# A change to a kernel

A Trainium2 kernel in raw Bass. Each change is traced through the code before it is run; then its result is given, and at the end why.

## The inputs

From the reference program:

~~~python
D_MODEL = 2048
BATCH = 1
SEQ = 256
DEPTH = 1
CHUNK = 64
Q_BLOCK = 128
ROPE_THETA = 10000.0
EPS = 1e-6
MIX_WIDTH = D_MODEL
HEAD_DIM = 128
A_WIDTH = MIX_WIDTH // 2
B_WIDTH = MIX_WIDTH - A_WIDTH
A_HEADS = A_WIDTH // HEAD_DIM
B_HEADS = B_WIDTH // HEAD_DIM
IDX_HEADS = 16
IDX_DIM = 64
TOPK_MAX = 256
SPLITS = (A_WIDTH, A_WIDTH, A_WIDTH, A_WIDTH, IDX_HEADS * IDX_DIM, IDX_DIM, IDX_HEADS,
          B_WIDTH, B_WIDTH, B_WIDTH, B_WIDTH)
N_IN = sum(SPLITS)
DEPTH_2 = 2
N_A = DEPTH_2 // 2
N_B = DEPTH_2 - N_A
POOL_WINDOWS = (2, 4, 8, 16)
N_POOL_GROUPS = len(POOL_WINDOWS)
POOL_GROUP = D_MODEL // N_POOL_GROUPS
N_DIFF_HEADS = D_MODEL // 256
DIFF_HEAD_DIM = D_MODEL // N_DIFF_HEADS // 2
V_HEAD_DIM = 2 * DIFF_HEAD_DIM
ROT_DIM = DIFF_HEAD_DIM // 4
ROPE_THETA_2 = 500000.0
D_FF = -(-8 * D_MODEL // (3 * 256)) * 256
_drawn_inputs = setup_inputs
def setup_inputs(seed=0):
    out = dict(first_inputs(seed))
    for name, value in second_inputs(seed + 1).items():
        if name != "x":
            out[name + "_2"] = value
    return out
def setup_inputs(seed=0):
    import zlib
    import numpy as np
    out = dict(_drawn_inputs(seed))
    spreads = {}
    factors = {'norm_g': 6.629,
     'q_norm_g': 8.0,
     'k_norm_g': 8.0,
     'idx_k_norm_g': 8.0,
     'hgrn_lb_logits': 8.0,
     'hgrn_norm_g': 27.035,
     'lambda_k1_2': 200.0,
     'lambda_k2_2': 200.0,
     'norm_mix_pre_2': 8.0,
     'norm_mix_post_2': 8.0,
     'norm_ffn_pre_2': 6.196,
     'norm_ffn_post_2': 8.0,
     'pool_scale_2': 6.328,
     'kv_norm_2': 8.0,
     'subln_gain_2': 38.973,
     'lambda_q1_2': 8.0}
    for name, (base, spread) in spreads.items():
        noise = np.random.default_rng([zlib.crc32(name.encode()), seed]).standard_normal(out[name].shape)
        drawn = base * np.exp(spread * noise) if base else spread * noise
        out[name] = jnp.asarray(drawn.astype(out[name].dtype))
    for name, factor in factors.items():
        out[name] = (out[name] * factor).astype(out[name].dtype)
    return out
~~~

## The kernel

This version passes the check below. Parts that the changes do not touch are left out, as marked.

~~~python
import numpy as np
import concourse.bass as bass
from concourse import mybir
F32 = mybir.dt.float32
F32R = mybir.dt.float32r
I32 = mybir.dt.int32
ALU = mybir.AluOpType
ACT = mybir.ActivationFunctionType
AX = mybir.AxisListType
P = 128
D = 2048
KT = D // P
T = 256
TT = T // P
HALF = 512
GW = 2 * HALF
# ... lines 17 to 24 left out
FT = FF // P
FG = FF // HALF
# ... lines 27 to 77 left out
def plan(stages):
    slab, bank_uses, used = 0, [0] * 4, [0] * RAW
    last = {("raw", r): -RAW + r for r in range(RAW)} | {("split", r): -CREDIT + r for r in range(CREDIT)}
    for st in stages:
        st.slab0, st.bank0, st.raw0 = slab, list(bank_uses), list(used)
        st.raw_per_group = [sum(1 for s in range(st.slabs) if s % RAW == r) for r in range(RAW)]
# ... lines 84 to 87 left out
        st.back = {}
        for kind, slots in (("raw", RAW), ("split", st.split_slots)):
            for g in range(st.groups):
                for s in range(st.slabs):
# ... lines 92 to 94 left out
                    st.back[kind, s] = min(back, st.back.get((kind, s), back))
# ... lines 96 to 100 left out
def build(nc, t_in, out):
# ... lines 102 to 106 left out
    def sem(name):
        sems[name] = nc.alloc_semaphore(name)
        return sems[name]
# ... lines 110 to 117 left out
    x = at("x", [P, TT, D], X0)
# ... lines 119 to 130 left out
    m_a = at("m_a", [P, TT, D], A0 + 16)
    gain_a = at("gain_a", [P, D], A0)
# ... lines 133 to 160 left out
    gate = at("gate", [P, D], G0 + 79)
    ang = at("ang", [P, 4, TT * 96], G0 + 79)
    mod_row = at("mod_row", [P, 4 * SEG], G0 + 48)
    m_g = at("m_g", [P, TT, D], G0)
    gain_g = at("gain_g", [P, D], G0 + 16)
    pscale = at("pscale", [P, D], G0 + 24)
    xn = at("xn", [P, TT, D], G0 + 32)
    bands = at("bands", [P, len(POOL_W), TT, T], G0 + 48)
    kv = at("kv", [P, 4, TT, GW], G0)
    q2 = at("q2", [P, TT, D], G0 + 48)
# ... lines 171 to 175 left out
    o2 = at("o2", [P, TT, D], G0 + 64)
# ... lines 177 to 183 left out
    gated = at("gated", [P, TT, HALF], S0 + 1)
    ik2 = at("ik2", [P, TT, P], S0 + 1)
    pstat = at("pstat", [P, 5, 32], S0 + 2)
    stats = at("stats", [P, 256], S0 + 5)
    c_split2 = at("c_split2", [P, KT, 2], S0 + 6, F32R)
    c_hi, c_lo = c_split2[:, :, 0], c_split2[:, :, 1]
    ones = stats[:, 250:251]
# ... lines 191 to 194 left out
    rstd, c_col, lb_col = stats[:, 12:14], at("c_col", [P, KT], S0 + 6.3125), at("lb_col", [P, KT], S0 + 6.375)
# ... lines 196 to 199 left out
    nmax, esum, rsum = stats[:, 64:96], stats[:, 96:128], stats[:, 128:160]
    ssd, dstd = stats[:, 160:176], stats[:, 176:192]
    lam_s, lam_e, nlam = stats[:, 192:194], stats[:, 194:196], stats[:, 196:197]
    N_MIX, N_POOL, N_FFN0, N_KV, N_Q, N_FFN1, B_SHIFT, B_SCALE = range(8)
    acc = nc.alloc_psum_tensor("acc", [P, 4, HALF], F32)
    wk = nc.alloc_psum_tensor("wk", [P, 4, HALF], F32)
    def rows_of(w):
        return w.rearrange("(k p) n -> k p n", p=P)
    def wide(w, col0=0, groups=None):
        n = (groups or (w.shape[1] - col0) // GW)
        v = w[:, col0:col0 + n * GW].rearrange("(k p) (g n) -> k g p n", p=P, n=GW)
        return lambda g, s, part: (v[2 * s + part, g], (part * GW, (part + 1) * GW), None)
# ... lines 212 to 216 left out
    def pool_src(g, s, part):
        v = t_in["w_pool_2"][0, 2 * g + s].rearrange("(k p) n -> p k n", p=P)
        return v[:, 2 * part:2 * part + 2, :], (part * 2 * HALF, (part + 1) * 2 * HALF), HALF
    def ffn_src(l):
        vs = [t_in[n][l].rearrange("(s k p) (g n) -> s g p k n", p=P, n=HALF, k=2)
              for n in ("w_ffn_gate_2", "w_ffn_up_2")]
        return lambda g, s, part: (vs[part][s, g], (part * HALF, None), "part")
# ... lines 224 to 229 left out
    S = Stage
    st_ada = S("ada", 4, 8, 2, 2, HALF, 1, wide(ada_w, 0, 4), c_pair)
    st_in1 = S("in1", 5, 8, 2, 2, HALF, 2, wide(w_in, 0, 5), h)
    st_small = S("small", 1, 2, 8, 1, SMALL, 2, small_src, h, cols=8 * SMALL)
    st_in2 = S("in2", 4, 8, 2, 2, HALF, 2, wide(w_in, 5 * SEG + SMALL, 4), h)
    st_gate = S("gate", 2, 8, 2, 2, HALF, 1, wide(ada_w, 2 * D, 2), None, direct=True)
    st_out = S("out", 2, 8, 2, 2, HALF, 2, wide(t_in["w_out"][0]), h)
    st_pool = S("pool", 2, 2, 4, 2, HALF, 2, pool_src, h)
    st_gu = [S(f"gu{l}", FG, 8, 2, 2, HALF, 2, ffn_src(l), h) for l in range(2)]
    st_down = [S(f"down{l}", 2, FT // 2, 2, 2, HALF, 2, wide(t_in["w_ffn_down_2"][l]), gt) for l in range(2)]
    st_k = S("k", 2, 8, 2, 2, HALF, 2, wide(t_in["w_kv_2"], 0, 2), h)
    st_v = S("v", 2, 8, 2, 2, HALF, 2, wide(t_in["w_kv_2"], D, 2), h)
    st_q = S("q", 2, 8, 2, 2, HALF, 2, wide(t_in["w_q_2"][0]), h)
    st_o = S("o", 2, 8, 2, 2, HALF, 2, wide(t_in["w_o_2"][0]), h)
    stages = [st_ada, st_in1, st_small, st_in2, st_gate, st_out, st_pool, st_gu[0], st_down[0],
              st_k, st_q, st_v, st_o, st_gu[1], st_down[1]]
    st_k.gain, st_q.gain, st_v.gain = N_KV, N_Q, N_KV
# ... lines 247 to 251 left out
    hi_made = sem("hi_made")
    slab_split = sem("slab_split")
# ... lines 254 to 257 left out
        sem(n) for n in ("consts_in", "rows_in", "gains_in", "x_in", "pos_in", "bc_in", "phase_in"))
    m_gained = sem("m_gained")
    gate_b_in, pool_in, post0_in, diff_in, post1_in = (
        sem(n) for n in ("gate_b_in", "pool_in", "post0_in", "diff_in", "post1_in"))
    vec_step, act_step, pool_step = sem("vec_step"), sem("act_step"), sem("pool_step")
    rows_turned, cols_out, c_silu, c_split = sem("rows_turned"), sem("cols_out"), sem("c_silu"), sem("c_split")
    angles_ready, tables_ready = sem("angles_ready"), sem("tables_ready")
# ... lines 265 to 270 stand in the diff
    turned, h_hi_made, h_ready = sem("turned"), sem("h_hi_made"), sem("h_ready")
    seg_out = sem("seg_out")
    seg_out_a = sem("seg_out_a")
    g_turned, g_hi_made, g_ready = sem("g_turned"), sem("g_hi_made"), sem("g_ready")
# ... lines 275 to 293 left out
    lam_sums, lam_exp, mix1_in, vec_drained = sem("lam_sums"), sem("lam_exp"), sem("mix1_in"), sem("vec_drained")
# ... lines 295 to 299 left out
    def pool_sum(pool, step, src, dst):
        w = src.shape[-1]
        while w > 1:
            w //= 2
            o = src[:, :, 0:w] if w > 1 else dst.unsqueeze(2)
            step(pool.tensor_tensor(o, src[:, :, 0:w], src[:, :, w:2 * w], ALU.add))
    def bank_order(st):
        if st is st_pool:
# ... lines 308 to 317 left out
    def bank_wait(eng, st, g, t, n):
        b = st.bank(t, n)
        if st is st_pool:
# ... lines 321 to 329 left out
    for st in stages:
        st.done0 = list(done)
        if st.direct:
            continue
        for t in range(st.tiles):
            for n in range(st.halves):
                ends = (t == 1) if st is st_pool else (t == st.tiles - 1 and n == st.halves - 1)
# ... lines 337 to 341 left out
    def _(sp):
# ... lines 343 to 348 left out
        def load(st, g, s):
# ... lines 350 to 354 left out
            else:
# ... lines 356 to 358 left out
                if st is st_out and s < RAW:
                    sp.wait_ge(gate_used, st_gate.groups * st_gate.slabs - RAW + s + 1)
            for part in range(2):
                src, (a, b), how = st.src(g, s, part)
                if how is None:
# ... lines 364 to 369 left out
        for i, st in enumerate(stages):
            if st is st_ada:
# ... lines 372 to 384 left out
        for t in range(TT):
            sp.wait_ge(x_ready, 6 + t + 1)
# ... lines 387 to 389 left out
    def _(pe):
        pe.sem_inc(slab_used, CREDIT)
        def product(st, g, s):
            pe.wait_ge(slab_split, slab_no(st, g, s) + 1)
            slot = s % st.split_slots
            if st.lhs is h:
                k_end = (2 * g + s + 1) * 4 if st is st_pool else (s + 1) * st.kt
                pe.wait_ge(h_ready, KT * turn_no[st.name] + k_end)
            if st.lhs is gt:
                pe.wait_ge(g_ready, 2 + 2 * FG * (1 + (st is st_down[1])))
            kts = KT if st.lhs is not gt else FT
            for t in range(st.tiles):
                for n in ([s] if st is st_pool else range(st.halves)):
                    b = st.bank(t, n)
                    if s == 0 or st is st_pool:
                        pe.wait_ge(acc_free[b], g + (st.bank0[b] + 1))
                    for kk in range(st.kt):
                        k = s * st.kt + kk
                        first, last = k == 0, k == kts - 1
                        if st is st_pool:
                            k, first, last = (2 * g + s) * 4 + kk, kk == 0, kk == 3
                        a = (kk if st is st_pool else kk * st.halves + n) * st.width
                        w_hi, w_lo = hi_slots[slot][:, a:a + st.width], lo_slots[slot][:, a:a + st.width]
                        o = acc[0:2, b, :] if st is st_ada else acc[:, b, 0:st.width]
                        if st is st_ada:
# ... lines 415 to 421 left out
                    ends_slab = (t == st.tiles - 1) and (st is st_pool or n == st.halves - 1)
# ... lines 423 to 426 left out
        def run(st):
            if st.groups == 1 or st is st_pool:
                for g in range(st.groups):
                    for s in range(st.slabs):
                        product(st, g, s)
            else:
                with pe.Fori(0, st.groups) as g:
                    for s in range(st.slabs):
                        product(st, g, s)
# ... lines 436 to 443 left out
        def turn_and_start(j, fill, st, slabs, waits={}):
# ... lines 445 to 471 left out
        def xn_block(k, t):
            return xn[:, t, k * P:(k + 1) * P]
# ... lines 474 to 483 left out
        def mod_columns(g):
            for k in range(GW // P):
                ins = pe.matmul(wk[:, 3, g * (GW // P) + k:g * (GW // P) + k + 1],
                                mod_row[0:2, g * GW + k * P:g * GW + (k + 1) * P],
# ... lines 488 to 500 left out
        turn_and_start(0, turner(xn_block), st_in1, 8)
        run(st_small)
        run(st_in2)
        pieces = [0]
        def gate_pieces(count):
            for _ in range(count):
# ... lines 507 to 516 left out
                a = kk * GW + n * HALF
                mm = pe.matmul(acc[:, b, :], c_col[:, k:k + 1].to_broadcast([P, P]), raw[:, r, a:a + HALF],
# ... lines 519 to 699 left out
        turn_and_start(4, turner(x_block), st_k, 8, {0: (x_half, 4), 4: (x_ready, 4)})
        run(st_q)
# ... lines 702 to 751 left out
        for n in range(V_STEPS):
# ... lines 753 to 760 left out
            for hd in D_VALUES_AT.get(n, ()):
# ... lines 762 to 764 left out
        turn_and_start(5, turner(lambda k, t: o2[:, t, k * P:(k + 1) * P]), st_o, 8,
# ... lines 766 to 768 left out
    def _(act):
        steps = [0]
        def step(ins):
            steps[0] += 1
            ins.then_inc(act_step, 1)
            act.wait_ge(act_step, steps[0])
        def conv(st, g, s):
            r, slot = s % RAW, s % st.split_slots
            act.wait_ge(raw_landed[r], landed_at(st, g, s))
            act.wait_ge(slab_used, CREDIT + slab_no(st, g, s) - st.back["split", s] + 1)
            if st.gain is None:
                act.activation(hi_slots[slot][:, 0:st.cols], raw[:, r, 0:st.cols], ACT.Copy).then_inc(hi_made, 1)
                return
            for kk in range(2):
                c, k = slice(kk * GW, (kk + 1) * GW), 2 * s + kk
                ins = act.activation(hi_slots[slot][:, c], raw[:, r, c], ACT.Copy, scale=gcols[:, st.gain, k:k + 1])
            ins.then_inc(hi_made, 1)
        def run(st, evac, post=None, begun=False, between=None, between_at=0):
            ahead = 3 if post else st.split_slots
            nxt = follow.get(st.name)
            def rest(g, after, first=ahead):
                for s in range(first, st.slabs):
                    conv(st, g, s)
                wide_ring = st is st_ada and after and after[0] is st
                if after:
                    conv(*after, 0)
                if wide_ring:
                    conv(*after, 1)
                    conv(*after, 2)
                evac(g)
                if after:
                    conv(*after, 3 if wide_ring else 1)
                if post:
                    if after and after[0] is st:
                        conv(*after, 2)
                    post(g)
            first = 4 if begun else ahead
            peeled = min(between_at + 1, st.groups - 1)
            for g in range(peeled):
                rest(g, (st, g + 1), first)
                if between and g == between_at:
                    between()
                first = ahead
            if st.groups - 1 > peeled:
                with act.Fori(peeled, st.groups - 1) as g:
                    rest(g, (st, g + 1))
            rest(st.groups - 1, (nxt, 0) if nxt else None, first)
        def split_turned(j, st, gain=None, shift=None):
            for i in range(KT // 2):
                if i in (4, 6) and st is not st_pool:
                    conv(st, 0, i // 2)
                act.wait_ge(turned, 8 * j + i + 1)
                for kk in range(2):
                    k = 2 * i + kk
                    src = wk[:, i % 4, kk * T:(kk + 1) * T]
                    if gain is None:
                        ins = act.activation(h_hi[:, k, :], src, ACT.Copy)
                    elif shift is None:
# ... lines 827 to 831 left out
        def squares(j):
            for t in range(TT):
                act.wait_ge(x_ready, 2 * (j - 2) + t + 1)
                act.activation(xn[:, t], x[:, t], ACT.Square, accum_out=stats[:, t:t + 1]).then_inc(x_squares, 1)
        for i, (name, l) in enumerate((("norm_g", 0), ("norm_mix_pre_2", 0), ("norm_ffn_pre_2", 0), ("kv_norm_2", None),
                                       ("norm_mix_pre_2", 1), ("norm_ffn_pre_2", 1))):
            v = t_in[name] if l is None else t_in[name][l]
            act.dma_start(rows[i * KT:(i + 1) * KT, :], v.rearrange("(k p) -> k p", p=P)).then_inc(gains_in, 16)
        act.dma_start(rows[6 * KT:8 * KT, :], t_in["ada_b"][0, 0:2 * D].rearrange("(k p) -> k p", p=P)
# ... lines 841 to 847 left out
        conv(st_ada, 0, 0)
        conv(st_ada, 0, 1)
        def ada_evac(g):
            for n in range(2):
                bank_wait(act, st_ada, g, 0, n)
                ins = act.activation(mod_row[0:2, bass.ds((g * 2 + n) * HALF, HALF)], acc[0:2, n, :], ACT.Copy)
                ins.then_inc(acc_free[n], 1)
        conv(st_ada, 0, 2)
        conv(st_ada, 0, 3)
        run(st_ada, ada_evac)
        act.wait_ge(mod_ready, 1)
        split_turned(0, st_in1, gain=gs, shift=sh)
# ... lines 860 to 865 left out
        def seg_evac(st, seg0):
            def evac(g):
                for t in range(TT):
                    bank_wait(act, st, g, t, 0)
                    act.activation(proj[:, g + seg0, t, 0:HALF], acc[:, st.bank(t, 0), :], ACT.Copy
                                   ).then_inc(acc_free[st.bank(t, 0)], 1)
            return evac
# ... lines 873 to 879 left out
        run(st_in1, seg_evac(st_in1, 0), begun=True, between=tables, between_at=1)
        drain_out(1)
        run(st_small, small_evac)
        drain_out(1)
        run(st_in2, seg_evac(st_in2, 5))
# ... lines 885 to 890 left out
        for i in range(0, len(dsts), 2):
            act.wait_ge(a_turned, i + 1)
            d, b = dsts[i]
            dst = kiT[:] if d is None else d[:, b:b + 2, :].rearrange("p a t -> p (a t)")
# ... lines 895 to 903 left out
        def a_exps(j):
# ... lines 905 to 907 left out
            for e in range(2):
                act.activation(probs[:, hp, e, 0:nk], probs[:, hp, e, 0:nk], ACT.Exp,
                               bias=nmax[:, 2 * j + e:2 * j + e + 1],
                               accum_out=esum[:, 2 * j + e:2 * j + e + 1]).then_inc(a_exp, 1)
# ... lines 912 to 946 left out
        conv(st_out, 0, 0)
        conv(st_out, 0, 1)
        for i in range(4):
            t, quad = i // 2, i % 2
            act.wait_ge(r_summed, i + 1)
# ... lines 952 to 961 stand in the diff
        def m_evac(st, norm_no):
            def evac(g):
                for i, (t, n) in enumerate(bank_order(st)):
                    qt = 2 * g + n
                    if norm_no or g or i:
                        act.wait_ge(m_squares, 8 * norm_no + 4 * g + i)
                    src = acc[:, st.bank(t, n), :]
                    if st is st_pool:
                        act.wait_ge(*free_at(st, g, t, n))
                        src = m_g[:, t, qt * HALF:(qt + 1) * HALF]
                    else:
                        bank_wait(act, st, g, t, n)
                    act.activation(gated[:, t, :], src, ACT.Square,
                                   accum_out=stats[:, 16 + 4 * t + qt:17 + 4 * t + qt]).then_inc(m_squares, 1)
            return evac
        run(st_pool, m_evac(st_pool, 0))
        def ffn(l):
            st = st_gu[l]
            def evac(g):
                for t in range(TT):
                    bank_wait(act, st, g, t, 0)
                    act.activation(gated[:, t, :], acc[:, st.bank(t, 0), :], ACT.Silu,
                                   scale=rstd[:, t:t + 1]).then_inc(acc_free[st.bank(t, 0)], 1)
            def post(g):
                for i in range(2):
                    act.wait_ge(g_turned, 2 * g + (2 * FG * l + i + 1))
                    act.activation(g_hi[:, bass.ds(4 * g + 2 * i, 2), :].rearrange("p k t -> p (k t)"), wk[:, i, :],
# ... lines 989 to 1002 stand in the diff
                b = st.bank(t, 0)
                bank_wait(act, st, g, t, 0)
                act.activation(kv[:, g0 + g, t, 0:HALF], acc[:, b, :], ACT.Copy, scale=rstd[:, t:t + 1]
                               ).then_inc(acc_free[b], 1)
        run(st_k, k_evac, begun=True)
        drain_out(1)
        def q_evac(g):
            for t in range(TT):
                bank_wait(act, st_q, g, t, 0)
                act.activation(q2[:, t, g * GW:g * GW + HALF], acc[:, st_q.bank(t, 0), :], ACT.Copy,
                               scale=rstd[:, t:t + 1]).then_inc(acc_free[st_q.bank(t, 0)], 1)
        run(st_q, q_evac)
        drain_out(1)
        def d_exps(hd):
            for t in range(TT):
                j, nk = 2 * hd + t, (t + 1) * P
                act.wait_ge(d_max, j + 1)
                for e in range(2):
                    act.activation(s2[:, j % 4, e, 0:nk], s2[:, j % 4, e, 0:nk], ACT.Exp,
                                   bias=nmax[:, 2 * j + e:2 * j + e + 1],
                                   accum_out=esum[:, 2 * j + e:2 * j + e + 1]).then_inc(d_exp, 1)
        def d_squares(hd):
            act.wait_ge(d_summed, hd + 1)
            for t in range(TT):
# ... lines 1027 to 1029 left out
                act.activation(gated[:, 0, 0:VD], (wk if hd < 4 else acc)[:, hd % 4, t * VD:(t + 1) * VD], ACT.Square,
                               accum_out=ssd[:, j:j + 1]).then_inc(d_squared, 1)
        for n in range(V_STEPS):
            if n % 8 == 7:
                k_evac(n // 8, st_v, 2)
            if n + 2 < V_STEPS:
                conv(st_v, (n + 2) // 8, (n + 2) % 8)
            else:
                conv(st_o, 0, n + 2 - V_STEPS)
# ... lines 1039 to 1054 left out
            for hd in D_VALUES_AT.get(n, ()):
# ... lines 1056 to 1058 left out
        split_turned(5, st_o)
        run(st_o, m_evac(st_o, 2), begun=True)
        ffn(1)
    @block.vector
    def _(vec):
        steps, drained = [0], [0]
        def step(ins):
            steps[0] += 1
            ins.then_inc(vec_step, 1)
            vec.wait_ge(vec_step, steps[0])
        def conv(st, g, s):
            r, slot = s % RAW, s % st.split_slots
            vec.wait_ge(hi_made, slab_no(st, g, s) + 1)
            if st.gain is None:
                vec.tensor_tensor(lo_slots[slot][:, 0:st.cols], raw[:, r, 0:st.cols], hi_slots[slot][:, 0:st.cols], ALU.subtract
                                  ).then_inc(slab_split, 1)
                return
            for kk in range(2):
                c, k = slice(kk * GW, (kk + 1) * GW), 2 * s + kk
# ... lines 1078 to 1090 stand in the diff
                    conv(*after, 1)
                    conv(*after, 2)
                evac(g)
                if after:
                    conv(*after, 3 if wide_ring else 1)
                if post:
                    if after and after[0] is st:
                        conv(*after, 2)
                    post(g)
            first = 4 if begun else ahead
            peeled = min(between_at + 1, st.groups - 1)
            for g in range(peeled):
                rest(g, (st, g + 1), first)
                if between and g == between_at:
                    between()
                first = ahead
            if st.groups - 1 > peeled:
                with vec.Fori(peeled, st.groups - 1) as g:
                    rest(g, (st, g + 1))
            rest(st.groups - 1, (nxt, 0) if nxt else None, first)
        def rsqrt(y, ss, n, t1, t2):
            step(vec.tensor_scalar(t1, ss, 1.0 / n, EPS, ALU.mult, ALU.add))
            step(vec.tensor_scalar(y.bitcast(I32), t1.bitcast(I32), -0.5, float(0x5F3759DF), ALU.mult, ALU.add))
            for _ in range(3):
                step(vec.tensor_tensor(t2, y, y, ALU.mult))
                step(vec.scalar_tensor_tensor(out=t2, in0=t2, scalar=-0.5, in1=t1, op0=ALU.mult, op1=ALU.mult))
                step(vec.scalar_tensor_tensor(out=y, in0=t2, scalar=1.5, in1=y, op0=ALU.add, op1=ALU.mult))
        def split_turned(j, st, gain=None, shift=None):
            x_at = {3: 2, 4: 4, 6: 6}.get(j)
# ... lines 1120 to 1125 stand in the diff
                for kk in range(2):
                    k = 2 * i + kk
                    src = wk[:, i % 4, kk * T:(kk + 1) * T]
                    if gain is None:
                        vec.tensor_tensor(h_lo[:, k, :], src, h_hi[:, k, :], ALU.subtract).then_inc(h_ready, 1)
                    elif shift is None:
                        vec.scalar_tensor_tensor(out=h_lo[:, k, :], in0=src, scalar=gain[:, k:k + 1],
                                                 in1=h_hi[:, k, :], op0=ALU.mult, op1=ALU.subtract).then_inc(h_ready, 1)
                    else:
                        if k >= 2:
                            vec.wait_ge(h_ready, KT * j + k - 1)
                        step(vec.tensor_scalar(h_raw[:, k % 2], src, gain[:, k:k + 1], shift[:, k:k + 1], ALU.mult,
# ... lines 1138 to 1144 stand in the diff
            vec.sem_inc(acc_free[b], 1)
        vec.sem_inc(g_ready, 2)
        vec.wait_ge(rows_turned, 1)
        vec.tensor_copy(c_col[:], wk[:, 1, 0:KT]).then_inc(cols_out, 1)
# ... lines 1149 to 1152 left out
        conv(st_ada, 0, 0)
        conv(st_ada, 0, 1)
        vec.wait_ge(rows_turned, 2)
        step(vec.tensor_copy(gcols[:].rearrange("p a k -> p (a k)"), wk[:, 0, 0:P]))
        conv(st_ada, 0, 2)
        conv(st_ada, 0, 3)
        run(st_ada, lambda g: None)
        vec.wait_ge(mod_turned, 1)
        step(vec.tensor_tensor(sh[:], wk[:, 3, 0:KT], gcols[:, B_SHIFT, :], ALU.add))
        step(vec.tensor_tensor(gs[:], wk[:, 3, KT:2 * KT], gcols[:, B_SCALE, :], ALU.add))
        vec.scalar_tensor_tensor(out=gs[:], in0=gs[:], scalar=1.0, in1=gcols[:, N_MIX, :], op0=ALU.add, op1=ALU.mult
                                 ).then_inc(mod_ready, 1)
        vec.wait_ge(mod_ready, 1)
        split_turned(0, st_in1, gain=gs, shift=sh)
        def seg_evac(st, seg0):
            def evac(g):
                for t in range(TT):
                    bank_wait(vec, st, g, t, 1)
                    vec.tensor_scalar(proj[:, g + seg0, t, HALF:SEG], acc[:, st.bank(t, 1), :], 1.0, None, ALU.mult
                                      ).then_inc(acc_free[st.bank(t, 1)], 1)
            return evac
        def tables():
            l0, l1, mx = lb_col[:, 0:8], lb_col[:, 8:16], stats[:, 24:32]
# ... lines 1176 to 1190 left out
            step(vec.tensor_scalar(A[3], A[2], 1.0 / TWO_PI, MAGIC, ALU.mult, ALU.add))
            step(vec.tensor_scalar(A[3], A[3], MAGIC, None, ALU.subtract))
            for c in (C1, C2, C3):
                step(vec.scalar_tensor_tensor(out=A[2], in0=A[3], scalar=-c, in1=A[2], op0=ALU.mult, op1=ALU.add))
# ... lines 1195 to 1198 left out
            vec.tensor_scalar(A[1], A[3], -1.0, float(np.pi / 2), ALU.mult, ALU.add).then_inc(angles_ready, 1)
# ... lines 1200 to 1202 left out
        run(st_in1, seg_evac(st_in1, 0), begun=True, between=tables)
        drain_out()
        run(st_small, lambda g: None)
        run(st_in2, seg_evac(st_in2, 5))
        drain_out()
        def gate_evac(g):
            vec.wait_ge(gate_used, st_gate.slabs * (g + 1))
            for n in range(2):
# ... lines 1211 to 1213 left out
                vec.tensor_tensor(gate[:, b * HALF:(b + 1) * HALF], acc[:, b, :], gate[:, b * HALF:(b + 1) * HALF], ALU.add
# ... lines 1215 to 1223 left out
        for t in range(TT):
            nk = (t + 1) * P
            for f in range(8):
                j = 8 * t + f
                vec.wait_ge(i_relu, j + 1)
                for b in range(2):
# ... lines 1230 to 1233 left out
                    else:
                        vec.wait_ge(i_summed, 2 * j + b)
                        ins = vec.scalar_tensor_tensor(out=score[:, t, 0:nk], in0=r, scalar=w, in1=score[:, t, 0:nk],
                                                       op0=ALU.mult, op1=ALU.add)
# ... lines 1238 to 1245 left out
        def a_mask(j):
# ... lines 1247 to 1251 left out
            vec.scalar_tensor_tensor(out=probs[:, hp, :, 0:nk],
                                     in0=wk[:, j % 2, :].rearrange("p (e k) -> p e k", e=2)[:, :, 0:nk],
                                     scalar=HD ** -0.5, in1=keep[:, t:t + 1, 0:nk].to_broadcast([P, 2, nk]),
                                     op0=ALU.mult, op1=ALU.add).then_inc(a_masked, 1)
            vec.wait_ge(a_masked, j + 1)
            vec.tensor_reduce(nmax[:, 2 * j:2 * j + 2], probs[:, hp, :, 0:nk], AX.X, ALU.max, negate=True
# ... lines 1258 to 1276 left out
        lb, omlb = stats[:, 32:40], stats[:, 40:48]
        vec.wait_ge(lb_exp, 1)
        step(vec.tensor_tensor(omlb, lb_col[:, 0:8], lb_col[:, 8:16], ALU.add))
        step(vec.reciprocal(omlb, omlb))
        step(vec.tensor_tensor(lb, lb_col[:, 0:8], omlb, ALU.mult))
        step(vec.tensor_scalar(omlb, lb, -1.0, 1.0, ALU.mult, ALU.add))
        vec.wait_ge(r_act, 4)
        for hd in range(HEADS):
            ins = vec.tensor_scalar(r_e[:, hd, :], r_e[:, hd, :], omlb[:, hd:hd + 1], lb[:, hd:hd + 1], ALU.mult, ALU.add)
        step(ins)
        vec.tensor_scalar(r_k[:], r_e[:], -1.0, 1.0, ALU.mult, ALU.add).then_inc(r_forget, 1)
        vec.wait_ge(r_log, 1)
        for hd in range(HEADS):
            ins = vec.tensor_tensor_scan(r_b[:, hd, :], chunk_start[:], r_e[:, hd, :], 0.0, ALU.mult, ALU.add)
# ... lines 1291 to 1295 left out
        vec.tensor_tensor(by_chunk(r_kl), b_c[:, :, CHUNK - 1:CHUNK].to_broadcast([P, chunks, CHUNK]), b_c,
                          ALU.subtract).then_inc(r_d_last, 1)
        vec.tensor_tensor(by_chunk(r_e), b_c, b_c[:, :, CHUNK // 2 - 1:CHUNK // 2].to_broadcast([P, chunks, CHUNK]),
# ... lines 1299 to 1308 left out
        for i in range(4):
# ... lines 1310 to 1313 left out
            vec.copy_predicated(r_at[:, t, 4 * quad:4 * quad + 4, :], mask_i[:].unsqueeze(1).to_broadcast([P, 4, P]),
                                wk[:, i, :].rearrange("p (a c) -> p a c", a=4)).then_inc(r_masked, 1)
        for i in range(6):
# ... lines 1317 to 1322 left out
            else:
                vec.wait_ge(r_state, i - 1)
                for c in range(4):
                    hd = 4 * quad + c
                    end = n * CHUNK + CHUNK - 1
                    ins = vec.scalar_tensor_tensor(out=r_st[:, n, hd, :], in0=r_st[:, n - 1, hd, :],
                                                   scalar=r_b[:, hd, end:end + 1], in1=wk[:, i % 4, c * P:(c + 1) * P],
                                                   op0=ALU.mult, op1=ALU.add)
            ins.then_inc(r_state, 1)
        conv(st_out, 0, 0)
        conv(st_out, 0, 1)
        ss, rr = stats[:, 48:64], stats[:, 200:216]
        for i in range(4):
            vec.wait_ge(r_squared, i + 1)
            ins = vec.tensor_reduce(ss[:, 4 * i:4 * i + 4], r_sq[:, i], AX.X, ALU.add)
        step(ins)
        rsqrt(rr, ss, HD, stats[:, 216:232], stats[:, 232:248])
# ... lines 1340 to 1347 left out
        split_turned(1, st_out)
        def x_evac(g):
            for t in range(TT):
                for n in range(2):
                    b = st_out.bank(t, n)
                    c = slice((2 * g + n) * HALF, (2 * g + n + 1) * HALF)
                    bank_wait(vec, st_out, g, t, n)
                    vec.tensor_tensor(gated[:, t, :], acc[:, b, :], gate[:, c], ALU.mult).then_inc(acc_free[b], 1)
# ... lines 1356 to 1365 stand in the diff
                vec.tensor_scalar(bands[:, w, t, :], bands[:, w, t, :], rstd[:, t:t + 1], None, ALU.mult
                                  ).then_inc(bands_ready, 1)
        split_turned(2, st_pool, gain=gcols[:, N_POOL, :])
        def pool_evac(g):
            for n in range(2):
                for t in range(TT):
                    b = st_pool.bank(t, n)
                    c = slice((2 * g + n) * HALF, (2 * g + n + 1) * HALF)
                    bank_wait(vec, st_pool, g, t, n)
                    vec.tensor_tensor(m_g[:, t, c], acc[:, b, :], pscale[:, c], ALU.mult).then_inc(acc_free[b], 1)
        def m_evac(st, buf, gain, gain_in, norm_no):
            def evac(g):
                for i, (t, n) in enumerate(bank_order(st)):
                    b = st.bank(t, n)
                    c = slice((2 * g + n) * HALF, (2 * g + n + 1) * HALF)
                    vec.wait_ge(m_squares, 8 * norm_no + 4 * g + i + 1)
                    if g == 0 and i == 0:
                        vec.wait_ge(gain_in, 16)
                    vec.tensor_tensor(buf[:, t, c], acc[:, b, :], gain[:, c], ALU.mult).then_inc(acc_free[b], 1)
            return evac
        def add_normed(i, m, ready=None):
            vec.wait_ge(m_squares, 8 * (i + 1))
            step(vec.tensor_reduce(stats[:, 8:10], stats[:, 16:24].rearrange("p (t q) -> p t q", t=TT), AX.X, ALU.add))
            rsqrt(stats[:, 10:12], stats[:, 8:10], D, stats[:, 4:6], stats[:, 6:8])
            if ready:
                vec.wait_ge(*ready)
            else:
# ... lines 1393 to 1403 stand in the diff
            def evac(g):
                for t in range(TT):
                    vec.wait_ge(*free_at(st, g, t, 0))
                    bank_wait(vec, st, g, t, 1)
                    vec.scalar_tensor_tensor(out=gated[:, t, :], in0=acc[:, st.bank(t, 1), :], scalar=rstd[:, t:t + 1],
                                             in1=gated[:, t, :], op0=ALU.mult, op1=ALU.mult).then_inc(acc_free[st.bank(t, 1)], 1)
            def post(g):
                for i in range(2):
                    vec.wait_ge(g_hi_made, 2 * g + (2 * FG * l + i + 1))
                    k = bass.ds(4 * g + 2 * i, 2)
                    vec.tensor_tensor(g_lo[:, k, :].rearrange("p k t -> p (k t)"), wk[:, i, :],
                                      g_hi[:, k, :].rearrange("p k t -> p (k t)"), ALU.subtract).then_inc(g_ready, 1)
# ... lines 1416 to 1422 stand in the diff
        row_scale(3)
        def k_evac(g, st=st_k, g0=0):
            for t in range(TT):
                b = st.bank(t, 1)
                bank_wait(vec, st, g, t, 1)
                vec.tensor_scalar(kv[:, g0 + g, t, HALF:GW], acc[:, b, :], rstd[:, t:t + 1], None, ALU.mult
                                  ).then_inc(acc_free[b], 1)
        run(st_k, k_evac, begun=True)
        drain_out()
        def q_evac(g):
            for t in range(TT):
                b = st_q.bank(t, 1)
                bank_wait(vec, st_q, g, t, 1)
                vec.tensor_scalar(q2[:, t, g * GW + HALF:(g + 1) * GW], acc[:, b, :], rstd[:, t:t + 1], None,
                                  ALU.mult).then_inc(acc_free[b], 1)
        run(st_q, q_evac)
# ... lines 1439 to 1441 left out
        vec.tensor_reduce(lam_s, lam4[:, 0:2, :], AX.X, ALU.add).then_inc(lam_sums, 1)
        step(vec.tensor_scalar(sub_g[:], sub_g[:], 1.0 - LAMBDA_INIT, None, ALU.mult))
        def d_mask(hd):
            for t in range(TT):
# ... lines 1446 to 1449 left out
                vec.scalar_tensor_tensor(out=s2[:, j % 4, :, 0:nk],
                                         in0=wk[:, t, :].rearrange("p (e k) -> p e k", e=2)[:, :, 0:nk],
                                         scalar=HD ** -0.5,
                                         in1=causal[:, T - nk:T].unsqueeze(1).to_broadcast([P, 2, nk]),
                                         op0=ALU.mult, op1=ALU.add).then_inc(d_masked, 1)
                vec.wait_ge(d_masked, j + 1)
                vec.tensor_reduce(nmax[:, 2 * j:2 * j + 2], s2[:, j % 4, :, 0:nk], AX.X, ALU.max, negate=True
                                  ).then_inc(d_max, 1)
        def d_combine(hd):
# ... lines 1459 to 1463 left out
            for t in range(TT):
# ... lines 1465 to 1468 left out
                vec.scalar_tensor_tensor(out=w2[:, j % 4, 0:nk], in0=s2[:, j % 4, 1, 0:nk], scalar=r1,
                                         in1=w2[:, j % 4, 0:nk], op0=ALU.mult, op1=ALU.add).then_inc(d_combined, 1)
        for n in range(V_STEPS):
            if n % 8 == 7:
                k_evac(n // 8, st_v, 2)
            if n + 2 < V_STEPS:
                conv(st_v, (n + 2) // 8, (n + 2) % 8)
            else:
                conv(st_o, 0, n + 2 - V_STEPS)
            if n == 1:
                vec.wait_ge(lam_exp, 1)
                step(vec.tensor_tensor(nlam, lam_e[:, 1:2], lam_e[:, 0:1], ALU.subtract))
                step(vec.tensor_scalar(nlam, nlam, -LAMBDA_INIT, None, ALU.add))
# ... lines 1482 to 1491 left out
        for h0 in (0, 4):
            c = slice(2 * h0, 2 * h0 + 8)
            vec.wait_ge(d_squared, 2 * h0 + 8)
            rsqrt(dstd[:, c], ssd[:, c], VD, stats[:, 216:224], stats[:, 232:240])
            for hd in range(h0, h0 + 4):
                for t in range(TT):
                    j = 2 * hd + t
                    vec.scalar_tensor_tensor(out=o2[:, t, hd * VD:(hd + 1) * VD],
                                             in0=(wk if hd < 4 else acc)[:, hd % 4, t * VD:(t + 1) * VD],
# ... lines 1501 to 1507 stand in the diff
    def _(pool):
        steps = [0]
        def step(ins):
            steps[0] += 1
            ins.then_inc(pool_step, 1)
            pool.wait_ge(pool_step, steps[0])
        def rsqrt(n, count):
            ss, t1, t2, y = (pstat[:, i, 0:count] for i in range(4))
            step(pool.tensor_scalar(t1, ss, 1.0 / n, EPS, ALU.mult, ALU.add))
            step(pool.tensor_scalar(y.bitcast(I32), t1.bitcast(I32), -0.5, float(0x5F3759DF), ALU.mult, ALU.add))
            step(pool.tensor_scalar(t1, t1, -0.5, None, ALU.mult))
            for _ in range(3):
                step(pool.tensor_tensor(t2, y, y, ALU.mult))
                step(pool.tensor_tensor(t2, t2, t1, ALU.mult))
                step(pool.tensor_scalar(t2, t2, 1.5, None, ALU.add))
                step(pool.tensor_tensor(y, y, t2, ALU.mult))
            return y
        def rotate(v, heads, half, t, f0):
# ... lines 1526 to 1528 left out
            for e in range(2):
                c = cosine[:, t:t + 1, f0:f0 + half].to_broadcast([P, heads, half])
                s = sine[:, t:t + 1, f0:f0 + half].to_broadcast([P, heads, half])
                pool.tensor_tensor(a[:, :, e, :], v[:, :, e, :], c, ALU.mult)
                ins = pool.tensor_tensor(b[:, :, e, :], v[:, :, e, :], s, ALU.mult)
# ... lines 1534 to 1539 stand in the diff
        pool.dma_start(pos_i[:], t_in["positions"].rearrange("b (t p) -> p (b t)", p=P),
                       allow_slow_non_contiguous=True).then_inc(pos_in, 16)
        for name, dst in (("q_norm_g", qn_g), ("k_norm_g", kn_g), ("idx_k_norm_g", ik_g), ("hgrn_norm_g", rn_g)):
            pool.dma_start(dst[:], t_in[name][0:1, :].to_broadcast([P, dst.shape[1]])).then_inc(bc_in, 16)
        pool.wait_ge(x_in, 16 * TT)
        step(pool.tensor_tensor(xn[:], x[:], x[:], ALU.mult))
        pool_sum(pool, step, xn[:], pstat[:, 0, 0:TT])
        y = rsqrt(D, TT)
        for t in range(TT):
            pool.tensor_tensor(xn[:, t], x[:, t], y[:, t:t + 1].to_broadcast([P, D]), ALU.mult).then_inc(xn_ready, 1)
# ... lines 1550 to 1559 left out
        for t in range(TT):
            v = ikw[:, t, 0:IDX_D]
            step(pool.tensor_tensor(v, v, y[:, t:t + 1].to_broadcast([P, IDX_D]), ALU.mult))
# ... lines 1563 to 1567 left out
        for seg, g in ((A_Q, qn_g), (A_K, kn_g)):
# ... lines 1569 to 1574 left out
            for t in range(TT):
                v = proj[:, seg, t, :].rearrange("p (h d) -> p h d", d=HD)
                step(pool.tensor_tensor(v, v, y[:, 8 * t:8 * t + 8].unsqueeze(2).to_broadcast([P, HEADS, HD]), ALU.mult))
                step(pool.tensor_tensor(v, v, g[:].unsqueeze(1).to_broadcast([P, HEADS, HD]), ALU.mult))
                rotate(proj[:, seg, t, :].rearrange("p (h e d) -> p h e d", h=HEADS, e=2), HEADS, HD // 2, t, 0)
            pool.drain().then_inc(prepared, 1)
        pool.dma_start(gate[:], t_in["ada_b"][0:1, 2 * D:3 * D].to_broadcast([P, D])).then_inc(gate_b_in, 16)
        pool.wait_ge(gates_silu, 2)
        for t in range(TT):
            v = proj[:, R_G, t, :].rearrange("p (h d) -> p h d", d=HD)
            ins = pool.tensor_tensor(v, v, rn_g[:].unsqueeze(1).to_broadcast([P, HEADS, HD]), ALU.mult)
# ... lines 1586 to 1594 left out
        pool.dma_start(pscale[:], t_in["pool_scale_2"][0:1, :].to_broadcast([P, D])).then_inc(pool_in, 16)
        pool.dma_start(gain_g[:], t_in["norm_mix_post_2"][0:1, :].to_broadcast([P, D])).then_inc(pool_in, 16)
        pool.wait_ge(pool_in, 48)
        for i in range(8):
            t, n = bank_order(st_pool)[i % 4]
# ... lines 1600 to 1607 stand in the diff
            pool.dma_start(dst, t_in["consts"][:, a:a + w]).then_inc(diff_in, 16)
        for i, name in enumerate(("lambda_q1_2", "lambda_q2_2", "lambda_k1_2", "lambda_k2_2")):
            pool.dma_start(lam4[:, i, :], t_in[name][0:1, :].to_broadcast([P, HD])).then_inc(diff_in, 16)
        pool.dma_start(sub_g[:], t_in["subln_gain_2"][0:1, :].to_broadcast([P, VD])).then_inc(diff_in, 16)
        pool.wait_ge(diff_in, 16 * 7)
        for buf, rotated, n in ((kv, k2_rotated, 0), (q2, q2_rotated, 1)):
            pool.wait_ge(seg_out, 3 + n)
            pool.wait_ge(seg_out_a, 4 + n)
            for g in range(2):
                for t in range(TT):
                    part = kv[:, g, t, :] if buf is kv else q2[:, t, g * GW:(g + 1) * GW]
                    v = part.rearrange("p (h d) -> p h d", d=HD)
                    x1, x2 = v[:, :, 0:ROT], v[:, :, ROT:2 * ROT]
                    cs = rope2[:, t:t + 1, 0:ROT].to_broadcast([P, HEADS, ROT])
                    sn = rope2[:, t:t + 1, ROT:2 * ROT].to_broadcast([P, HEADS, ROT])
                    tm = [rtmp[:, i, :].rearrange("p (h d) -> p h d", h=HEADS) for i in range(4)]
                    for o, a, b in ((tm[0], x1, cs), (tm[1], x2, sn), (tm[2], x2, cs), (tm[3], x1, sn)):
                        ins = pool.tensor_tensor(o, a, b, ALU.mult)
                    step(ins)
                    pool.tensor_tensor(x1, tm[0], tm[1], ALU.subtract)
                    step(pool.tensor_tensor(x2, tm[2], tm[3], ALU.add))
# ... lines 1629 to 1636 stand in the diff
        'norm_ffn_post_2', 'w_pool_2', 'pool_scale_2', 'kv_norm_2', 'w_kv_2', 'w_q_2', 'lambda_q1_2', 'lambda_k1_2',
        'lambda_q2_2', 'lambda_k2_2', 'subln_gain_2', 'w_o_2', 'w_ffn_gate_2', 'w_ffn_up_2', 'w_ffn_down_2']
def kernel(**inputs):
    from concourse import bacc, mybir as mb
# ... lines 1641 to 1648 left out
    out = nc.dram_tensor("out", (1, T, D), F32, kind="ExternalOutput").ap()
# ... lines 1650 to 1652 left out
~~~

## The check

Each version is built for the chip and then run in the instruction-level simulator with its race detector on. The run must end, and the outputs must be finite and agree with the reference within bounds. A version can fail by a data race, a semaphore race, a deadlock, NaN or inf, wrong values, a read of memory that it has not written, or a refusal by the build. The simulator fills memory that was never written with NaN and refuses most reads of bytes that still belong to an earlier tile. The race detector takes semaphore waits and drains, with what follows from them, as order. Queue order serves between TensorE's matmuls and transposes, except in the row-tile case below; on another engine it does not order a compute instruction's write after an earlier compute instruction's read, whatever the distance. It also counts as data races, when nothing orders them, two engines on one PSUM bank and 32-partition quadrant, reads included; two matmuls from different row tiles of one tiling mode into one bank and quadrant; and two Pool instructions in which different Q7 cores both read or both write the same 16 partitions, the cores being counted from each operand's start partition. A wait on an engine's compute instruction covers its earlier compute instructions. Most reads of SBUF or PSUM bytes last written under another tensor's name are refused, padding included.

## Change 1, to the kernel above

~~~diff
--- before.py
+++ after.py
@@ -265,6 +265,7 @@
     mod_turned, mod_ready = sem("mod_turned"), sem("mod_ready")
     x_squares, xn_ready, x_ready = sem("x_squares"), sem("xn_ready"), sem("x_ready")
     x_half = sem("x_half")
+    m_rstd_ready = sem("m_rstd_ready")
     x_piece = sem("x_piece")
     bands_ready = sem("bands_ready")
     rstd_ready = sem("rstd_ready")
@@ -952,10 +953,16 @@
             act.activation(r_sq[:, i].rearrange("p a d -> p (a d)"), acc[:, i, :], ACT.Square).then_inc(r_squared, 1)
         split_turned(1, st_out)
         def x_squared(g):
+            if g == 0:
+                return
+            act.wait_ge(x_piece, 4)
+            for t in range(TT):
+                act.activation(xn[:, t, 0:GW], x[:, t, 0:GW], ACT.Square, accum_out=stats[:, 16 + 3 * t:17 + 3 * t]
+                               ).then_inc(x_squares, 1)
             for t in range(TT):
                 for n in range(2):
-                    c, q = slice((2 * g + n) * HALF, (2 * g + n + 1) * HALF), 16 + 4 * t + 2 * g + n
-                    act.wait_ge(x_piece, 4 * g + 2 * t + n + 1)
+                    c, q = slice(GW + n * HALF, GW + (n + 1) * HALF), 17 + 3 * t + n
+                    act.wait_ge(x_piece, 4 + 2 * t + n + 1)
                     act.activation(xn[:, t, c], x[:, t, c], ACT.Square, accum_out=stats[:, q:q + 1]).then_inc(x_squares, 1)
         run(st_out, x_squared, begun=True)
         split_turned(2, st_pool, gain=gcols[:, N_POOL, :])
@@ -989,14 +996,14 @@
                                    ACT.Copy).then_inc(g_hi_made, 1)
             split_turned(3 if l == 0 else 6, st, gain=gcols[:, (N_FFN0, N_FFN1)[l], :])
             squares(2 + 2 * l)
-            act.wait_ge(x_squares, 10 + 4 * l)
+            act.wait_ge(x_squares, 8 + 4 * l)
             act.wait_ge(rstd_ready, (1, 3)[l])
             run(st, evac, post, begun=True)
             run(st_down[l], m_evac(st_down[l], 1 + 2 * l))
         ffn(0)
         split_turned(4, st_k)
         squares(3)
-        act.wait_ge(x_squares, 12)
+        act.wait_ge(x_squares, 10)
         act.wait_ge(rstd_ready, 2)
         def k_evac(g, st=st_k, g0=0):
             for t in range(TT):
@@ -1078,13 +1085,16 @@
                 ins = vec.scalar_tensor_tensor(out=lo_slots[slot][:, c], in0=raw[:, r, c], scalar=gcols[:, st.gain, k:k + 1],
                                                in1=hi_slots[slot][:, c], op0=ALU.mult, op1=ALU.subtract)
             ins.then_inc(slab_split, 1)
-        def run(st, evac, post=None, begun=False, between=None, between_at=0):
+        def run(st, evac, post=None, begun=False, between=None, between_at=0, hold=False):
             ahead = 3 if post else st.split_slots
             nxt = follow.get(st.name)
             def rest(g, after, first=ahead):
                 for s in range(first, st.slabs):
                     conv(st, g, s)
                 wide_ring = st is st_ada and after and after[0] is st
+                if hold and not (after and after[0] is st):
+                    evac(g)
+                    return
                 if after:
                     conv(*after, 0)
                 if wide_ring:
@@ -1120,6 +1130,10 @@
             if x_at:
                 vec.wait_ge(x_ready, x_at)
             for i in range(KT // 2):
+                if i == 0 and st is not st_o and j:
+                    conv(st, 0, 0)
+                if i == 4 and st is not st_o and j and st is not st_out:
+                    conv(st, 0, 1)
                 if i in (4, 6) and st is not st_pool:
                     conv(st, 0, i // 2)
                 vec.wait_ge(h_hi_made, KT * j + 2 * i + 2)
@@ -1138,7 +1152,7 @@
                                                ALU.add))
                         vec.tensor_tensor(h_lo[:, k, :], h_raw[:, k % 2], h_hi[:, k, :], ALU.subtract).then_inc(h_ready, 1)
         def row_scale(j):
-            vec.wait_ge(x_squares, 2 * j + 6)
+            vec.wait_ge(x_squares, 2 * j + 4)
             rsqrt(rstd[:], stats[:, 0:2], D, stats[:, 4:6], stats[:, 6:8])
             vec.sem_inc(rstd_ready, 1)
         for b in range(4):
@@ -1356,10 +1370,10 @@
                     vec.wait_ge(*free_at(st_out, g, t, n))
                     vec.tensor_tensor(x[:, t, c], x[:, t, c], gated[:, t, :], ALU.add).then_inc(x_piece, 1)
                     vec.wait_ge(x_piece, 4 * g + 2 * t + n + 1)
-        run(st_out, x_evac, begun=True)
+        run(st_out, x_evac, begun=True, hold=True)
         vec.wait_ge(pool_in, 48)
-        vec.wait_ge(x_squares, 8)
-        step(vec.tensor_reduce(stats[:, 0:2], stats[:, 16:24].rearrange("p (t q) -> p t q", t=TT), AX.X, ALU.add))
+        vec.wait_ge(x_squares, 6)
+        step(vec.tensor_reduce(stats[:, 0:2], stats[:, 16:22].rearrange("p (t q) -> p t q", t=TT), AX.X, ALU.add))
         rsqrt(rstd[:], stats[:, 0:2], D, stats[:, 4:6], stats[:, 6:8])
         for w in range(len(POOL_W)):
             for t in range(TT):
@@ -1393,11 +1407,11 @@
                 vec.drain().then_inc(vec_drained, 1)
                 drained[0] += 1
                 vec.wait_ge(vec_drained, drained[0])
-            for signal, c in ((x_half, slice(0, D // 2)), (x_ready, slice(D // 2, D))):
-                for t in range(TT):
-                    vec.scalar_tensor_tensor(out=x[:, t, c], in0=m[:, t, c], scalar=stats[:, 10 + t:11 + t],
-                                             in1=x[:, t, c], op0=ALU.mult, op1=ALU.add).then_inc(signal, 1)
-        run(st_pool, pool_evac)
+            vec.sem_inc(m_rstd_ready, 1)
+            for t in range(TT):
+                vec.scalar_tensor_tensor(out=x[:, t, 0:GW], in0=m[:, t, 0:GW], scalar=stats[:, 10 + t:11 + t],
+                                         in1=x[:, t, 0:GW], op0=ALU.mult, op1=ALU.add).then_inc(x_half, 1)
+        run(st_pool, pool_evac, hold=True)
         add_normed(0, m_g, (m_gained, 8))
         def ffn(l):
             st = st_gu[l]
@@ -1416,7 +1430,7 @@
             split_turned(3 if l == 0 else 6, st, gain=gcols[:, (N_FFN0, N_FFN1)[l], :])
             row_scale(2 + 2 * l)
             run(st, evac, post, begun=True)
-            run(st_down[l], m_evac(st_down[l], m_a, gain_a, (post0_in, post1_in)[l], 1 + 2 * l))
+            run(st_down[l], m_evac(st_down[l], m_a, gain_a, (post0_in, post1_in)[l], 1 + 2 * l), hold=True)
             add_normed(1 + 2 * l, m_a)
         ffn(0)
         split_turned(4, st_k)
@@ -1501,7 +1515,7 @@
                                              scalar=dstd[:, j:j + 1], in1=sub_g[:], op0=ALU.mult, op1=ALU.mult
                                              ).then_inc(d_normed, 1)
         split_turned(5, st_o)
-        run(st_o, m_evac(st_o, m_g, gain_g, mix1_in, 2), begun=True)
+        run(st_o, m_evac(st_o, m_g, gain_g, mix1_in, 2), begun=True, hold=True)
         add_normed(2, m_g)
         ffn(1)
     @block.gpsimd
@@ -1534,6 +1548,12 @@
             step(ins)
             pool.tensor_tensor(v[:, :, 0, :], a[:, :, 0, :], b[:, :, 1, :], ALU.subtract)
             step(pool.tensor_tensor(v[:, :, 1, :], a[:, :, 1, :], b[:, :, 0, :], ALU.add))
+        def other_half(i, m):
+            pool.wait_ge(m_rstd_ready, i + 1)
+            for t in range(TT):
+                r, c = stats[:, 10 + t:11 + t], slice(GW, D)
+                step(pool.tensor_tensor(m[:, t, c], m[:, t, c], r.to_broadcast([P, GW]), ALU.mult))
+                pool.tensor_tensor(x[:, t, c], x[:, t, c], m[:, t, c], ALU.add).then_inc(x_ready, 1)
         for name, dst in (("inv_freq", inv_freq), ("chunk_causal", chunk_causal), ("chunk_start", chunk_start)):
             a, w = CONSTS[name]
             pool.dma_start(dst[:], t_in["consts"][:, a:a + w]).then_inc(phase_in, 16)
@@ -1600,8 +1620,10 @@
             c = slice((2 * (i // 4) + n) * HALF, (2 * (i // 4) + n + 1) * HALF)
             pool.wait_ge(m_squares, i + 1)
             pool.tensor_tensor(m_g[:, t, c], m_g[:, t, c], gain_g[:, c], ALU.mult).then_inc(m_gained, 1)
+        other_half(0, m_g)
         pool.wait_ge(slab_used, CREDIT + slab_no(st_gu[0], FG - 1, 7) + 1)
         pool.dma_start(gain_a[:], t_in["norm_ffn_post_2"][0:1, :].to_broadcast([P, D])).then_inc(post0_in, 16)
+        other_half(1, m_a)
         pool.wait_ge(x_ready, 4)
         for name, dst in (("causal", causal[:]), ("rope2", rope2[:].rearrange("p t f -> p (t f)"))):
             a, w = CONSTS[name]
@@ -1629,8 +1651,10 @@
             pool.drain().then_inc(rotated, 1)
         pool.wait_ge(d_normed, TT * DIFF_H)
         pool.dma_start(gain_g[:], t_in["norm_mix_post_2"][1:2, :].to_broadcast([P, D])).then_inc(mix1_in, 16)
+        other_half(2, m_g)
         pool.wait_ge(slab_used, CREDIT + slab_no(st_gu[1], FG - 1, 7) + 1)
         pool.dma_start(gain_a[:], t_in["norm_ffn_post_2"][1:2, :].to_broadcast([P, D])).then_inc(post1_in, 16)
+        other_half(3, m_a)
     block.__exit__(None, None, None)
 _INS = ['x', 'c', 'positions', 'ada_w', 'ada_b', 'norm_g', 'w_in', 'q_norm_g', 'k_norm_g', 'idx_k_norm_g',
         'hgrn_lb_logits', 'hgrn_norm_g', 'w_out', 'norm_mix_pre_2', 'norm_mix_post_2', 'norm_ffn_pre_2',
~~~

### Trace

1. The hunks, in order.
   - New semaphore `m_rstd_ready`.
   - Act `x_squared`: group 0 returns at once; group 1 squares a 1024-wide half per `t`, then four 512-wide pieces, into stats columns 16 to 21.
   - Act waits on `x_squares`: `10 + 4 * l` becomes `8 + 4 * l`, and 12 becomes 10.
   - Vector `run` gains `hold`, which skips the conversions for the following stage.
   - Vector `split_turned` gains `conv(st, 0, 0)` at `i == 0` and `conv(st, 0, 1)` at `i == 4`. These touch `raw`, `lo_slots`, `slab_split`.
   - `row_scale` waits for `2 * j + 4`.
   - `run(st_out, ...)` holds; the wait becomes 6 and the reduce reads `stats[:, 16:22]`.
   - `add_normed` adds only columns 0 to 1023 of `x` and increments `m_rstd_ready`.
   - `st_pool`, `st_down[l]` and `st_o` runs hold.
   - Pool gets `other_half(i, m)`, called four times, incrementing `x_ready`.

2. Square counts and columns. For `t = 0` the half goes to column 16 and the pieces to 17 and 18; for `t = 1`, to 19, then 20 and 21. The reduce with `(t q)` over six columns gives q = 3 each. Increments are 2 + 4 = 6, and the vector waits for 6. After `squares(2)` the count is 8, and `row_scale(2)` waits for 8. `squares(3)` gives 10, matching `row_scale(3)` and the act wait. `squares(4)` gives 12, matching `8 + 4 * 1`. The numbers close.

3. Order of the squares against `x_evac`. Group 0 increments `x_piece` to 4, and act waits for 4 before reading columns 0 to 1023. Group 1 pieces wait for 5, 6, 7, 8. `x_evac` increments with t outer, n inner, the same order. This closes.

4. `other_half`. Pool reads `stats[:, 10 + t]` after `m_rstd_ready`, which follows a drain whose semaphore the vector waits on. Operands are SBUF only, so GpSimd may take them. The multiply and the add on one tile use the same start partition, so each Q7 core keeps its own 16 partitions, and `step` waits between them. For `m_g` in call 0, Pool itself issued the `m_gained` multiplies, and `add_normed` waits `m_gained` 8 before the increment. For `m_a`, the vector wrote it before the drain in `add_normed`, whose semaphore it waits on before its increment. `x_ready` rises 2 per call: 2, 4, 6, 8, matching `x_at` 2, 4, 6 and the store wait `6 + t + 1`. The single incrementing engine for `x_ready` is now Pool on these lines. This closes.

5. The moved conversions, stage by stage. Without `hold`, the last `rest` did `conv(*after, 0)`, `evac(g)`, `conv(*after, 1)`. With `hold`, it does only `evac(g)`. The `follow` table is left out, but the holding runs are `st_out`, `st_pool`, `st_down[l]`, `st_o`, and the stages that start next through `split_turned` are `st_pool` (j = 2), `st_gu[0]` (3), `st_k` (4) and `st_gu[1]` (6). In each, slab 0 comes at i = 0, slab 1 at i = 4, and slabs 2 and 3 at i = 4 and 6 for all but `st_pool`, which has two slabs. Each slab is converted once, in order.

6. The stages not preceded by a hold: `st_in1`, `st_out`, `st_o`. `st_in1` has j = 0, and `and j` excludes it from both new lines. `st_o` is excluded by `st is not st_o`; its slabs come in the V_STEPS loop at `conv(st_o, 0, n + 2 - V_STEPS)`. `st_out` has j = 1. The i = 4 line has `and st is not st_out`, but the i = 0 line reads `if i == 0 and st is not st_o and j:`, with no such term. Is slab 0 of `st_out` converted already? The vector block prints `conv(st_out, 0, 0)` and `conv(st_out, 0, 1)` ahead of `ss, rr = stats[:, 48:64], ...`, and the diff leaves them. So `split_turned(1, st_out)` converts slab 0 a second time.

7. Does the second conversion block? It waits `hi_made >= slab_no + 1`, already met, so nothing hangs. `st_out` has no gain among the printed settings, so the duplicate rewrites `lo_slots[0]` and does `.then_inc(slab_split, 1)`. Let N be `slab_no(st_out, 0, 0)`. Before `split_turned` the count is N + 2; after i = 0 it is N + 3. No printed line takes an increment back.

8. What does the extra increment let through? PE does `pe.wait_ge(slab_split, slab_no(st, g, s) + 1)`. Slab 2 needs N + 3, which the duplicate meets, while `conv(st_out, 0, 2)` runs only at i = 4. Does another wait cover it? `h_ready` for slab 2 needs `(s + 1) * st.kt` = 6 past the base, which the vector reaches at the end of i = 2, before the i = 4 conversion. Lines inside `turn_and_start` are left out and might delay slab 2, so slab 4 is tried next.

9. Slab 4 needs N + 5. Increments: conv 0, conv 1, duplicate 0, conv 2 (i = 4), conv 3 (i = 6) make exactly N + 5. `conv(st_out, 0, 4)` comes later, in `run(..., begun=True)` with first = 4. The `h_ready` wait for slab 4 is 10, and even slab 7's 16 covers only the vector's `split_turned`, not `run`. So PE's matmul reads of slab 4's lo slot are ordered only after conv 3, while the vector writes that slot with nothing ordering the two. `acc_free` concerns banks of earlier evacuations and does not cover it.

10. Middle and last trips. Slab 7 of group 0 needs N + 8, met by conv 6; group 1 shifts alike. The surplus of one persists into `st_pool`, `st_gu`, and every later stage, so products there may run against a lo slot that the vector is still writing. The act conversions are also affected: they wait on `slab_used`, which PE can now raise before the vector has finished reading `hi_slots`.

11. Other kinds of failure. All `slab_split` increments come from the vector, so a wait is not met by rival engines. Counts only run ahead, so no wait is starved. Wrong values could follow if PE did read an old lo part, but the unordered read and write at `st_out` come first.

12. Forecast: the squares, the Pool half and the held conversions close by count. The second conversion of `st_out` slab 0 leaves `slab_split` one too high, and PE reads `lo_slots` that the vector writes unordered. The slab 4 pair is unordered on every schedule, so a data race is expected first.

Verdict before the run: it fails with a data race (chance of passing: 4 in 100).

### Result

The version failed with a data race.

~~~text
RaceCondition: Single-core race (core 0)
READ(raw_49) without proper synchronization with prior op WRITE(raw_49) that updates raw_landed0 to 1040, but this READ only waited on raw_landed0 >= 1024. The prior op is SDMA packets on HWDGE queue of SP (qSPDynamicHW) engines 0,1,2,3,4,5,6,7,8,9,10,11,12,13,14,15 (#255 on engine 0).
Prior Instruction I-620 :  SP DMACopy out=[dt.float32@raw_49_set:[[8192, 128], [1, 1024]], R64[SP_bcreg0_lo:SP_bcreg0_hi]] in=[dt.float32@in_w_out_set:R[SP_tmp_618][[2048, 128], [1, 1024]], R64[SP_bcreg0_lo:SP_bcreg0_hi]] queue=qSPDynamicHW mode=Copy oob_is_err=True cce_op=AluOpType.bypass single_packet=False ant_dge_precooked=True  update:S[raw_landed0]+=16
Current Instruction I-11105 : DVE TensorTensor wait:S[hi_made]>=107 out=[dt.float32r@lo_51_set:[[4096, 128], [1, 2048]]] in=[dt.float32@raw_49_set:[[8192, 128], [1, 2048]], dt.float32r@hi_50_set:[[4096, 128], [1, 2048]]] op=AluOpType.subtract  update:S[slab_split]++1
~~~

## Trying a fix

Step 6 found it: the DVE read (`hi_made` >= 107) is the repeated `conv(st_out, 0, 0)`, while SP's refill takes `raw_landed0` from 1024 to 1040. Exclude `st_out`. Also, Pool's `x_ready` no longer covers Vector's half of `x`, so the final store likely needs `x_half`.

~~~diff
--- before.py
+++ after.py
@@ -386,4 +386,5 @@
         for t in range(TT):
             sp.wait_ge(x_ready, 6 + t + 1)
+            sp.wait_ge(x_half, 6 + t + 1)
             sp.dma_start(out[0, t * P:(t + 1) * P, :], x[:, t]).then_inc(stored, 16)
         sp.wait_ge(stored, 16 * TT)
@@ -1131,5 +1132,5 @@
                 vec.wait_ge(x_ready, x_at)
             for i in range(KT // 2):
-                if i == 0 and st is not st_o and j:
+                if i == 0 and st is not st_o and j and st is not st_out:
                     conv(st, 0, 0)
                 if i == 4 and st is not st_o and j and st is not st_out:
~~~

`st_out` slab 0 is converted once, so `slab_split` counts each slab once and SP's refill again follows the last read. Vector raises `x_half` twice in each of four `add_normed` calls, so the store's waits for 7 and 8 are met. If a left-out line already orders that half, the new wait is only redundant. The main risk is a fault between `other_half` and a buffer whose accesses are left out. Chance of passing: 84 in 100.

The patched version passed the check.

The pass confirms that one conversion of `st_out` slab 0 clears the report; the patched version was not run on a chip. That edit removes the repeat, adds no order and keeps the other held conversions. The `x_half` wait, a guess at left-out lines as the try says, was not tested alone: it either orders the final store after Vector's half of `x` or repeats an order already there.

## Why change 1 failed

The rule is the check's: a read on Vector of what an SP DMA wrote needs a wait that covers that write, and queue order on Vector supplies none against a DMA. Before the change each slab was converted once, and the SP reload likely waited for that conversion; the SP wait is left out. A repeat after the reload is released has only the old count behind it.

A chip would likely be harmed (not run): the Trainium skill's overview, "Trainium Architecture — The Big Picture", calls unsynced concurrent access to the same memory a real hazard, and `lo_slots[0]` could become new raw minus old hi.

The trace in hindsight. The forecast was right. Step 6 decided it, by finding the second conversion. The trace then followed its extra `slab_split` count to PE and `lo_slots`; step 7 says the repeat "rewrites `lo_slots[0]`" without testing its read of `raw`, the pair reported.

Step 11's "the unordered read and write at `st_out` come first" does not hold if it means that PE pair: the report names the SP reload against the vector's read. Step 4's "which follows a drain" is false for call 0: `add_normed(0, m_g, (m_gained, 8))` takes the `if ready:` branch, and the order comes from the `vec_step` waits of `rsqrt`.

Step 4's "This closes" also holds only for the counts. Pool's seventh and eighth `x_ready` increments follow `m_rstd_ready`, not the vector's later `x_half` adds, so `x_ready` alone does not order the SP store after the vector's columns 0 to 1023. The patched version waits for `x_half` as well; whether a left-out line already did so was not tested.

Step 9's count to N + 5 recounts correctly, but no run reported its race, which rests partly on left-out lines and goes with the same repair.

To carry over. When conversions move into a shared helper, list every stage that calls it and check that none still converts the same slab elsewhere; then follow a repeat's reads of its source ring as well as its extra semaphore increment.
